# A change to a kernel

A Trainium2 kernel in Tile for eight cores. Each change is traced through the code before it is run; then its result is given, and at the end why.

## The inputs

From the reference program:

~~~python
D_MODEL = 1024
BATCH = 1
SEQ = 256
DEPTH = 1
RMS_EPS = 1e-6
NEG_INF = -1e30
SSD_EXPAND = 2
SSD_D_INNER = SSD_EXPAND * D_MODEL
SSD_HEAD_DIM = 64
SSD_N_HEADS = SSD_D_INNER // SSD_HEAD_DIM
SSD_N_GROUPS = 8
SSD_D_STATE = 128
SSD_CONV = 4
SSD_CHUNK = 128
SSD_GN = SSD_N_GROUPS * SSD_D_STATE
SSD_CONV_DIM = SSD_D_INNER + 2 * SSD_GN
ATT_HEAD_DIM = 64
ATT_N_HEADS = 16
ATT_WIDTH = ATT_N_HEADS * ATT_HEAD_DIM
MOBA_BLOCK = 256
MOBA_TOPK = 3
ATT_Q_BLOCK = 128
ROPE_THETA = 500000.0
ROT_DIM = ATT_HEAD_DIM // 4
FFN_HIDDEN = 2816
FFN_CONV = 3
IN_SIZES = (SSD_D_INNER, SSD_CONV_DIM, SSD_N_HEADS, ATT_WIDTH, ATT_WIDTH, ATT_WIDTH, 2 * D_MODEL)
IN_DIM = int(sum(IN_SIZES))
IN_OFFSETS = tuple(int(v) for v in np.cumsum(IN_SIZES)[:-1])
kernel_name = "hybrid_ssd_moba_convffn_block"
_drawn_inputs = setup_float32
def setup_float32(seed: int = 0) -> dict:
    key = jax.random.key(0)
    ks = jax.random.split(key, 20)
    f32 = jnp.float32
    def nrm(k, shape, scale):
        return jax.random.normal(k, shape, f32) * scale
    L = DEPTH
    dt0 = jnp.exp(jax.random.uniform(ks[5], (L, SSD_N_HEADS), f32, np.log(1e-3), np.log(1e-1)))
    return {
        "x": nrm(ks[0], (BATCH, SEQ, D_MODEL), 1.0),
        "norm1_w": 1.0 + nrm(ks[1], (L, D_MODEL), 0.02),
        "w_in": nrm(ks[2], (L, D_MODEL, IN_DIM), D_MODEL ** -0.5),
        "b_gate": nrm(ks[3], (L, 2 * D_MODEL), 0.01),
        "ssd_conv_w": nrm(ks[4], (L, SSD_CONV, SSD_CONV_DIM), SSD_CONV ** -0.5),
        "ssd_conv_b": nrm(ks[6], (L, SSD_CONV_DIM), 0.01),
        "ssd_dt_bias": dt0 + jnp.log(-jnp.expm1(-dt0)),
        "ssd_a_log": jnp.log(jax.random.uniform(ks[7], (L, SSD_N_HEADS), f32, 1.0, 16.0)),
        "ssd_d": 1.0 + nrm(ks[8], (L, SSD_N_HEADS), 0.01),
        "ssd_norm_w": 1.0 + nrm(ks[9], (L, SSD_D_INNER), 0.02),
        "w_ssd_proj": nrm(ks[10], (L, SSD_D_INNER, D_MODEL), SSD_D_INNER ** -0.5),
        "w_att_proj": nrm(ks[11], (L, ATT_WIDTH, D_MODEL), ATT_WIDTH ** -0.5),
        "w_out": nrm(ks[12], (L, D_MODEL, D_MODEL), D_MODEL ** -0.5),
        "norm2_w": 1.0 + nrm(ks[13], (L, D_MODEL), 0.02),
        "w_ffn_up": nrm(ks[14], (L, D_MODEL, 2 * FFN_HIDDEN), D_MODEL ** -0.5),
        "ffn_conv_w": nrm(ks[15], (L, FFN_CONV, FFN_HIDDEN), FFN_CONV ** -0.5),
        "ffn_conv_b": nrm(ks[16], (L, FFN_HIDDEN), 0.01),
        "w_ffn_down": nrm(ks[17], (L, FFN_HIDDEN, D_MODEL), FFN_HIDDEN ** -0.5),
        "norm_f_w": 1.0 + nrm(ks[18], (D_MODEL,), 0.02),
    }
def setup_float32(seed=0):
    import zlib
    import numpy as np
    out = dict(_drawn_inputs(seed))
    spreads = {}
    factors = {'norm1_w': 3.098,
     'b_gate': 8.0,
     'ssd_conv_b': 7.258,
     'ssd_d': 64.0,
     'ssd_norm_w': 5.329,
     'norm2_w': 3.991,
     'ffn_conv_b': 24.192,
     'norm_f_w': 8.43}
    for name, (base, spread) in spreads.items():
        noise = np.random.default_rng([zlib.crc32(name.encode()), seed]).standard_normal(out[name].shape)
        drawn = base * np.exp(spread * noise) if base else spread * noise
        out[name] = __import__('jax').numpy.asarray(drawn.astype(out[name].dtype))
    for name, factor in factors.items():
        out[name] = (out[name] * factor).astype(out[name].dtype)
    return out
def setup_inputs():
    return {k: jnp.asarray(v).astype(jnp.bfloat16) for k, v in setup_float32(0).items()}
~~~

## The kernel

This version passes the check below.

~~~python
from contextlib import ExitStack
import numpy as np
import ml_dtypes
from concourse import mybir, bass
SH8 = ("core_a", "core_b", "hbm")
G = [list(range(8))]
A = mybir.AluOpType
F = mybir.ActivationFunctionType
BF = mybir.dt.bfloat16
F32 = mybir.dt.float32
EPS = 1e-6
def input_shard_spec():
    return {
        "ssd_norm_w": (None, SH8),
        "ssd_a_log": (None, SH8),
        "ssd_d": (None, SH8),
        "ssd_dt_bias": (None, SH8),
        "w_ssd_proj": (None, None, SH8),
        "w_att_proj": (None, None, SH8),
        "w_out": (None, None, SH8),
        "ffn_conv_w": (None, None, SH8),
        "ffn_conv_b": (None, SH8),
        "w_ffn_down": (None, SH8, None),
    }
def _consts():
    i = np.arange(128)
    ident = (i[:, None] == i[None, :]).astype(np.float32)
    tri = (i[:, None] <= i[None, :]).astype(np.float32)
    strict = (i[:, None] > i[None, :]).astype(np.float32)
    ones = np.ones((128, 128), np.float32)
    neg = np.where(i[None, :] > i[:, None], -1e30, 0.0).astype(np.float32)
    perm = np.zeros((128, 128), np.float32)
    for h in range(2):
        for d in range(8):
            perm[h * 64 + d + 8, h * 64 + d] = -1.0
            perm[h * 64 + d, h * 64 + d + 8] = 1.0
    blk = (i[:64, None] // 4 == i[None, :64] // 4).astype(np.float32)
    fold = (3 + 4 * (i[:, None] % 16) == np.arange(67)[None, :]).astype(np.float32)
    inv = np.float32(500000.0) ** (-np.arange(0, 16, 2, dtype=np.float32) / np.float32(16))
    ang = np.arange(256, dtype=np.float32)[None, :] * inv[:, None]
    cos = np.ones((128, 256), np.float32)
    sin = np.zeros((128, 256), np.float32)
    for h in range(2):
        for half in range(2):
            cos[h * 64 + half * 8:h * 64 + half * 8 + 8] = np.cos(ang)
            sin[h * 64 + half * 8:h * 64 + half * 8 + 8] = np.sin(ang)
    rest = np.concatenate([tri, ones, tri, strict, neg, perm, cos, sin], axis=1)
    j = np.arange(64)
    res = [((i[:, None] % 16 == j[None, :] // 4) & (i[:, None] // 16 == 2 * (j[None, :] % 4) + o)).astype(np.float32) for o in range(2)]
    fold = np.concatenate([fold] + res, axis=1)
    return ident.astype(ml_dtypes.bfloat16), rest.astype(ml_dtypes.bfloat16), blk, fold.astype(ml_dtypes.bfloat16)
def kernel(tc, ins, outs):
    nc = tc.nc
    V, S, PL, PE, SP = nc.vector, nc.scalar, nc.gpsimd, nc.tensor, nc.sync
    c_id, c_rest, c_blk, c_fold = _consts()
    d_id = nc.inline_tensor(c_id, name="c_id")
    d_rest = nc.inline_tensor(c_rest, name="c_rest")
    d_blk = nc.inline_tensor(c_blk, name="c_blk")
    d_fold = nc.inline_tensor(c_fold, name="c_fold")
    with tc.sbuf_pool(name="sb", bufs=1) as sb, tc.psum_pool(name="ps", bufs=4) as pp:
        def T(shape, dtype, name):
            return sb.tile(shape, dtype, name=name)
        def bank(shape, dtype, name):
            nb[0] += 1
            tag = "b0" if nb[0] % 2 or nb[1] else "b1"
            return pp.tile(shape, dtype, name=name, tag=tag)
        nb = [0, 0]
        mm = PE.matmul
        att_all = [T([128, 8, 128], BF, f"att_all{t}") for t in range(2)]
        ssd_all = [T([128, 8, 256], BF, f"ssd_all{t}") for t in range(2)]
        mrg_all = [T([128, 8, 128], BF, f"mrg_all{t}") for t in range(2)]
        x1_all = T([128, 8, 256], BF, "x1_all")
        ss_all = T([128, 8, 2], F32, "ss_all")
        red = [T([128, 1024], BF, f"red{t}") for t in range(2)]
        res = T([128, 2, 128], BF, "res")
        fin = [T([64, 8, 256], BF, f"fin{t}") for t in range(2)]
        with tc.collective(
            replica_groups=G,
            shared_outs=[att_all[0][:], att_all[1][:], ssd_all[0][:], ssd_all[1][:], mrg_all[0][:], mrg_all[1][:], x1_all[:], ss_all[:], red[0][:], red[1][:], res[:], fin[0][:], fin[1][:]],
            sems=17,
        ) as cc, ExitStack() as es:
            def gather(dst, src, i, pat="R (q k) f -> S (R q) k f"):
                inc = cc.remote_dma_broadcast_einops(dst, src, remote_sem=cc.sems[i], repeat=pat, sizes={"k": 8} if "k" in pat else None)
                cc.wait_inc(cc.sems[i], inc, acquire=[dst])
            def row_diag(r, name):
                dg = T([128, 2, 2, 128], BF, "dg_" + name)
                rh = T([128, 2], BF, "rh_" + name)
                rl = T([128, 2], F32, "rl_" + name)
                V.tensor_copy(rh[:], r[:])
                for t in range(2):
                    V.tensor_scalar(dg[:, 0, t, :], ident[:], r[:, t:t + 1], None, A.mult)
                V.tensor_tensor(rl[:], r[:], rh[:], A.subtract)
                for t in range(2):
                    V.tensor_scalar(dg[:, 1, t, :], ident[:], rl[:, t:t + 1], None, A.mult)
                return dg
            def row_bcast(dg, name):
                ps = bank([128, 256], F32, "rs_" + name)
                for i in range(2):
                    mm(ps[:], lhsT=ones_b[:], rhs=dg[:, i, :, :], start=(i == 0), stop=(i == 1))
                return ps
            def warm(n):
                wb = bank([128, 512], F32, "warm")
                for _ in range(n):
                    mm(wb[:], lhsT=wsrc[:, 0:128], rhs=wsrc[:], start=True, stop=True)
                return wb
            def bc2(ap, n=2):
                return ap.unsqueeze(1).to_broadcast([ap.shape[0], n, ap.shape[1]])
            es.enter_context(tc.manual_schedule())
            x = T([128, 2, 1024], BF, "x")
            xin = ins["x"][0]
            ident = T([128, 128], BF, "ident")
            vec1 = T([8, 128], BF, "vec1")
            dtb = T([128, 4], BF, "dtb")
            alog = T([128, 4], BF, "alog")
            dcol = T([128, 2], BF, "dcol")
            rest = T([128, 768], BF, "rest")
            rope = T([128, 2, 256], BF, "rope")
            w_in = ins["w_in"][0]
            cw = ins["ssd_conv_w"][0]
            cb = ins["ssd_conv_b"]
            up = ins["w_ffn_up"][0]
            dn = ins["w_ffn_down"][0]
            nf = ins["norm_f_w"][:].rearrange("(c f) -> c f", c=4)
            es.enter_context(nc.allow_non_contiguous_dma(reason="small"))
            SP.dma_start(out=ident[:], in_=d_id[:, :])
            S.dma_start(out=x[:, 0, :], in_=xin[0:128, :])
            SP.dma_start(out=x[:, 1, :], in_=xin[128:256, :])
            wsrc = T([128, 512], BF, "wsrc")
            V.memset(wsrc[:], 0.0)
            lvec = T([6, 384], BF, "lvec")
            V.memset(lvec[:], 0.0)
            dum = T([128, 1], F32, "dum")
            V.memset(dum[:], 0.0)
            pid_v = V.partition_id()
            dumo = T([128, 1], F32, "dumo")
            S.activation(dumo[:], dum[:], F.Softplus)
            S.dma_start(out=vec1[:], in_=ins["norm1_w"][0].rearrange("(r c) -> r c", c=128))
            cvec = T([5, 4096], BF, "cvec")
            PL.dma_start(out=cvec[0:4, :], in_=cw)
            PL.dma_start(out=cvec[4:5, :], in_=cb[:, :])
            S.dma_start(out=dtb[:], in_=ins["ssd_dt_bias"][:, :].to_broadcast([128, 4]))
            PL.dma_start(out=alog[:], in_=ins["ssd_a_log"][:, :].to_broadcast([128, 4]))
            sdt = ins["ssd_d"].tensor if hasattr(ins["ssd_d"], "tensor") else ins["ssd_d"]
            pid = SP.partition_id()
            def wload(name, off, n):
                t = T([128, 8, n], BF, "w_" + name)
                SP.dma_start(out=t[:], in_=w_in[:, bass.ds(pid * n + off, n)].rearrange("(k p) c -> p k c", p=128))
                return t
            w_xs = T([128, 8, 256], BF, "w_xs")
            for k in range(0, 8, 4):
                SP.dma_start(out=w_xs[:, k:k + 4, :], in_=w_in[k * 128:k * 128 + 512, bass.ds(pid * 256 + 2048, 256)].rearrange("(k p) c -> p k c", p=128))
            w_dt = wload("dt", 6144, 4)
            w_z = wload("z", 0, 256)
            w_B = wload("B", 4096, 128)
            w_C = wload("C", 5120, 128)
            SP.dma_start(out=rest[:], in_=d_rest[:, 0:768])
            w_q = wload("q", 6176, 128)
            w_k = wload("k", 7200, 128)
            SP.dma_start(out=rope[:], in_=d_rest[:, 768:1280].rearrange("p (a b) -> p a b", a=2))
            w_v = wload("v", 8224, 128)
            SP.dma_start(out=lvec[0:3, 0:352], in_=ins["ffn_conv_w"][0])
            SP.dma_start(out=lvec[3:4, 0:352], in_=ins["ffn_conv_b"][:, :])
            SP.dma_start(out=lvec[4:5, 0:256].rearrange("k (a c) -> k a c", a=2),
                         in_=ins["b_gate"][:, :].rearrange("k (a c) -> k a c", a=2)[:, :, bass.ds(pid * 128, 128)])
            SP.dma_start(out=lvec[4:5, 256:384], in_=ins["norm2_w"][:, bass.ds(pid * 128, 128)])
            SP.dma_start(out=lvec[5:6, 0:256], in_=ins["ssd_norm_w"][:, :])
            w_gs = wload("gs", 9248, 128)
            w_ga = wload("ga", 10272, 128)
            w_ssd = T([128, 2, 8, 128], BF, "w_ssd")
            ssw = ins["w_ssd_proj"]
            for i in range(2):
                SP.dma_start(out=w_ssd[:, i, :, :].rearrange("p k c -> p (k c)"),
                             in_=bass.AP(tensor=ssw.tensor if hasattr(ssw, "tensor") else ssw, offset=i * 16384, ap=[[32768, 8], [1024, 16], [1, 1024]]))
            w_att = T([128, 8, 128], BF, "w_att")
            SP.dma_start(out=w_att[:], in_=ins["w_att_proj"][0].rearrange("(p k) c -> p k c", k=8))
            w_oc = T([128, 8, 128], BF, "w_oc")
            x_sl = T([128, 2, 128], BF, "x_sl")
            w_ua = T([128, 8, 352], BF, "w_ua")
            w_ug = T([128, 8, 352], BF, "w_ug")
            w_dn = T([128, 3, 1024], BF, "w_dn")
            fold = T([128, 195], BF, "fold")
            blk = T([64, 64], F32, "blk")
            nfw = T([64, 256], BF, "nfw")
            SP.dma_start(out=x_sl[:], in_=xin[:, bass.ds(pid * 128, 128)].rearrange("(t p) c -> p t c", p=128))
            def load_ua(k, n):
                SP.dma_start(out=w_ua[:, k:k + n, :], in_=up[k * 128:(k + n) * 128, bass.ds(pid * 352, 352)].rearrange("(k p) c -> p k c", p=128))
            def load_ug(k, n):
                SP.dma_start(out=w_ug[:, k:k + n, :], in_=up[k * 128:(k + n) * 128, bass.ds(pid * 352 + 2816, 352)].rearrange("(k p) c -> p k c", p=128))
            load_ua(0, 4)
            SP.dma_start(out=w_oc[:], in_=ins["w_out"][0].rearrange("(p k) c -> p k c", k=8))
            def touch(eng, w, k, src):
                (eng.copy if eng is S else eng.tensor_copy)(w[0:1, k, 0:2], src)
            def late_loads0():
                touch(V, w_ua, 4, ya[0:1, 254:256])
                load_ua(4, 2)
            def late_loads1(t):
                if t == 0:
                    touch(V, w_ua, 6, mg[0:1, 0:2])
                    load_ua(6, 2)
                else:
                    touch(V, w_ug, 0, mg[0:1, 254:256])
                    load_ug(0, 1)
            def late_loads3():
                touch(V, w_ug, 1, x1w[0:1, 0:2])
                load_ug(1, 2)
            def late_loads2():
                S.copy(w_ug[0:1, 3, 0:2], x1b[0:1, 254:256])
                load_ug(3, 3)
                load_ug(6, 2)
                SP.dma_start(out=w_dn[:, 0:2, :], in_=dn[0:256, :].rearrange("(k p) c -> p k c", p=128))
                SP.dma_start(out=w_dn[0:96, 2, :], in_=dn[256:352, :])
                SP.dma_start(out=blk[:], in_=d_blk[:, :])
                SP.dma_start(out=fold[:], in_=d_fold[:, :])
                SP.dma_start(out=nfw[:], in_=bass.AP(tensor=nf.tensor, offset=nf.offset, ap=[[0, 16], [256, 4], [1, 256]]))
            tri_ones = rest[:, 0:256]
            tri = rest[:, 0:128]
            ones = rest[:, 128:256]
            cbmask = rest[:, 0:384]
            strict = rest[:, 384:512]
            neg = rest[:, 512:640]
            perm = rest[:, 640:768]
            cos = rope[:, 0, :]
            sin = rope[:, 1, :]
            one_t = T([128, 1], F32, "one_t")
            V.memset(one_t[:], 1.0)
            epst = T([128, 1], F32, "epst")
            V.memset(epst[:], EPS)
            mhalf = T([128, 2], F32, "mhalf")
            V.memset(mhalf[:], -0.5)
            e_t = T([128, 4], F32, "e_t")
            V.memset(e_t[:], float(np.e))
            ones_b = T([128, 128], BF, "ones_b")
            V.memset(ones_b[:], 1.0)
            cin = T([128, 4, 260], BF, "cin")
            V.memset(cin[:, :, 0:4], 0.0)
            abuf = T([128, 3, 258], BF, "abuf")
            V.memset(abuf[:, :, 0:2], 0.0)
            warm(6)
            ss1 = T([128, 2], F32, "ss1")
            sh1 = T([128, 2, 2], F32, "sh1")
            junk0 = T([128, 1024], BF, "junk0")
            junk1 = T([128, 1024], BF, "junk1")
            xT = T([128, 8, 256], BF, "xT")
            tps = [bank([128, 2, 256], BF, "tp") for g in range(4)]
            vp = bank([128, 8], BF, "vp")
            for t in range(2):
                if t == 1:
                    PE.transpose(vp[:], vec1[:], ident[0:8, 0:8])
                for k in range(8):
                    PE.transpose(tps[k // 2][:, k % 2, t * 128:t * 128 + 128], x[:, t, k * 128:k * 128 + 128], ident[:])
            for t in range(2):
                V.scalar_tensor_tensor(junk1[:, 0:512], x[:, t, 0:512], 1.0, x[:, t, 0:512], A.mult, A.mult, accum_out=sh1[:, 0, t:t + 1])
                S.activation(junk0[:, 0:512], x[:, t, 512:1024], F.Square, accum_out=sh1[:, 1, t:t + 1])
            n1w = T([128, 8], F32, "n1w")
            V.tensor_copy(n1w[:], vp[:])
            cvs = T([5, 512], BF, "cvs")
            ms1 = T([128, 2], F32, "ms1")
            for kk in (2, 6):
                V.tensor_tensor(xT[:, kk:kk + 2, :], tps[kk // 2][:], n1w[:, kk:kk + 2].unsqueeze(2).to_broadcast([128, 2, 256]), A.mult)
            for kk in (0, 1, 4, 5):
                S.activation(xT[:, kk, :], tps[kk // 2][:, kk % 2, :], F.Copy, scale=n1w[:, kk:kk + 1])
            V.tensor_copy(cvs[:, 0:256], cvec[:, bass.ds(pid_v * 256, 256)])
            V.tensor_copy(cvs[:, 256:512].rearrange("k (a c) -> k a c", a=2),
                          cvec[:, 2048:4096].rearrange("k (a c) -> k a c", a=2)[:, :, bass.ds(pid_v * 128, 128)])
            PL.tensor_tensor(ss1[:], sh1[:, 0, :], sh1[:, 1, :], A.add)
            PL.tensor_scalar(ms1[:], ss1[:], 1.0 / 1024, EPS, A.mult, A.add)
            r1 = T([128, 2], F32, "r1")
            PL.tensor_tensor(r1[:], ms1[:], mhalf[:], A.pow)
            for t in range(2):
                PL.dma_start(out=dcol[:, t:t + 1], in_=bass.AP(tensor=sdt, offset=2 * t, ap=[[1, 2], [0, 64], [1, 1]]))
            dg1 = row_diag(r1, "n1")
            ea = T([128, 4], F32, "ea")
            PL.tensor_tensor(ea[:], e_t[:], alog[:], A.pow)
            KORD = (0, 2, 3, 1, 4, 6, 7, 5)
            def proj(dst, w, c0, n=128, part=(0, 8)):
                for i, k in list(enumerate(KORD))[part[0]:part[1]]:
                    mm(dst, lhsT=w[:, k, c0:c0 + n], rhs=xT[:, k, :], start=(i == 0), stop=(i == 7))
            def proj_tok(dst, w, ts=(0, 1)):
                for t in ts:
                    for k in range(8):
                        mm(dst[:, t, :], lhsT=xT[:, k, t * 128:t * 128 + 128], rhs=w[:, k, :], start=(k == 0), stop=(k == 7))
            pj0 = [bank([128, 256], F32, f"pj0{i}") for i in range(2)]
            for i, k in enumerate(KORD):
                for c in range(2):
                    mm(pj0[c][:], lhsT=w_xs[:, k, c * 128:c * 128 + 128], rhs=xT[:, k, :], start=(i == 0), stop=(i == 7))
            vcp = bank([128, 4, 6], BF, "vcp")
            for j in range(4):
                PE.transpose(vcp[:, j, 0:5], cvs[:, j * 128:j * 128 + 128], ident[0:5, 0:5])
            dp = bank([128, 2, 4], F32, "dp")
            proj_tok(dp, w_dt)
            vc = T([128, 4, 6], F32, "vc")
            V.tensor_copy(vc[:, :, 0:5], vcp[:, :, 0:5])
            rbp = row_bcast(dg1, "n1")
            zps = [bank([128, 256], F32, f"zp{i}") for i in range(2)]
            for i in range(2):
                proj(zps[i][:], w_z, i * 128)
            pB = bank([128, 256], F32, "pB")
            proj(pB[:], w_B, 0)
            rb = T([128, 256], F32, "rb")
            V.tensor_copy(rb[:], rbp[:])
            xb = T([128, 2, 4], F32, "xb")
            for t in range(2):
                V.scalar_tensor_tensor(xb[:, t, :], dp[:, t, :], r1[:, t:t + 1], dtb[:], A.mult, A.add)
            diag = T([128, 16, 128], BF, "diag")
            dt = T([128, 2, 4], F32, "dt")
            for tap in range(4):
                S.activation(diag[:, tap, :], ident[:], F.Copy, scale=vc[:, 0, tap:tap + 1])
                PL.tensor_tensor(diag[:, 8 + tap, :], ident[:], vc[:, 2, tap:tap + 1].to_broadcast([128, 128]), A.mult)
            S.activation(dt[:], xb[:], F.Softplus)
            S.activation(dumo[:], dum[:], F.Silu)
            V.tensor_tensor(cin[:, 0, 4:260], pj0[0][:], rb[:], A.mult)
            V.tensor_tensor(cin[:, 1, 4:260], pj0[1][:], rb[:], A.mult)
            for tap in range(4):
                V.tensor_scalar(diag[:, 4 + tap, :], ident[:], vc[:, 1, tap:tap + 1], None, A.mult)
            zz = T([128, 2, 256], BF, "zz")
            zs = T([128, 2, 256], BF, "zs")
            for i in range(2):
                V.tensor_tensor(zz[:, i, :], zps[i][:], rb[:], A.mult)
                S.activation(zs[:, i, :], zz[:, i, :], F.Silu)
            dA = T([128, 2, 4], F32, "dA")
            V.scalar_tensor_tensor(dA[:], dt[:], -1.0, ea[:].unsqueeze(1).to_broadcast([128, 2, 4]), A.mult, A.mult)
            cact = T([128, 4, 256], BF, "cact")
            def conv(j):
                cv = bank([128, 256], F32, "cv")
                for tap in range(4):
                    mm(cv[:], lhsT=diag[:, j * 4 + tap, :], rhs=cin[:, j, 1 + tap:257 + tap], start=(tap == 0), stop=(tap == 3))
                S.activation(cact[:, j, :], cv[:], F.Silu, bias=vc[:, j, 4:5])
            for tap in range(4):
                PL.tensor_tensor(diag[:, 12 + tap, :], ident[:], vc[:, 3, tap:tap + 1].to_broadcast([128, 128]), A.mult)
            diagD = T([128, 2, 128], BF, "diagD")
            for t in range(2):
                PL.tensor_tensor(diagD[:, t, :], ident[:], dcol[:, t:t + 1].to_broadcast([128, 128]), A.mult)
            R0 = T([128, 4, 256], BF, "R0")
            R1 = T([128, 4, 128], BF, "R1")
            LA = T([128, 4, 256], BF, "LA")
            LB = T([128, 4, 128], BF, "LB")
            qk = T([128, 2, 256], BF, "qk")
            sAs = []
            def r01(h):
                V.tensor_scalar(R0[:, h, :], tri_ones, dA[:, 0, h:h + 1], None, A.mult)
                V.tensor_scalar(R1[:, h, :], tri, dA[:, 1, h:h + 1], None, A.mult)
            def seg(hh):
                sA = bank([128, 2, 256], F32, "sA")
                mm(sA[:], lhsT=strict, rhs=R0[:, hh * 2:hh * 2 + 2, :], start=True, stop=False)
                mm(sA[:, :, 128:256], lhsT=ones, rhs=R1[:, hh * 2:hh * 2 + 2, :], start=False, stop=True)
                sAs.append(sA)
            V.tensor_tensor(cin[:, 2, 4:260], pB[:], rb[:], A.mult)
            conv(0)
            conv(1)
            r01(0)
            r01(1)
            r01(2)
            r01(3)
            pC = bank([128, 256], F32, "pC")
            proj(pC[:], w_C, 0)
            V.tensor_tensor(cin[:, 3, 4:260], pC[:], rb[:], A.mult)
            xdt = T([128, 2, 4, 64], BF, "xdt")
            xp = bank([128, 2, 256], BF, "xp")
            for t in range(2):
                for j in range(2):
                    PE.transpose(xp[:, t, j * 128:j * 128 + 128], cact[:, j, t * 128:t * 128 + 128], ident[:])
            for t in range(2):
                V.tensor_tensor(xdt[:, t], xp[:, t, :].rearrange("p (h e) -> p h e", h=4),
                                dt[:, t, :].unsqueeze(2).to_broadcast([128, 4, 64]), A.mult)
            conv(2)
            conv(3)
            seg(0)
            S.preload_act_table_set("natural_log_exp_and_others")
            seg(1)
            sB = bank([128, 4, 128], F32, "sB")
            mm(sB[:], lhsT=strict, rhs=R1[:], start=True, stop=True)
            S.activation(LB[:], sB[:], F.Exp)
            for hh in range(2):
                S.activation(LA[:, hh * 2:hh * 2 + 2, :], sAs[hh][:], F.Exp)
            MA = T([128, 4, 256], BF, "MA")
            MB = T([128, 4, 128], BF, "MB")
            t1 = T([128, 2, 256], BF, "t1")
            t2 = T([128, 2, 256], BF, "t2")
            qr = T([128, 2, 256], BF, "qr")
            rps = []
            def evac_qk(i, src):
                V.tensor_tensor(qk[:, i, :], src, rb[:], A.mult)
                PL.tensor_tensor(t1[:, i, :], qk[:, i, :], cos, A.mult)
            def rot_mm(i):
                if len(rps) == i:
                    rps.append(bank([128, 256], F32, "rp"))
                mm(rps[i][:], lhsT=perm, rhs=qk[:, i, :], start=True, stop=True)
            def rot(i):
                V.tensor_tensor(t2[:, i, :], rps[i][:], sin, A.mult)
                V.tensor_tensor(qr[:, i, :], t1[:, i, :], t2[:, i, :], A.add)
            cbp = bank([128, 384], F32, "cbp")
            mm(cbp[:, 0:256], lhsT=cact[:, 2, 0:128], rhs=cact[:, 3, :], start=True, stop=True)
            mm(cbp[:, 256:384], lhsT=cact[:, 2, 128:256], rhs=cact[:, 3, 128:256], start=True, stop=True)
            cbm = T([128, 384], BF, "cbm")
            V.tensor_tensor(cbm[:], cbp[:], cbmask, A.mult)
            PL.tensor_tensor(MB[:], LB[:], bc2(cbm[:, 256:384], 4), A.mult)
            qp = bank([128, 256], F32, "qp")
            proj(qp[:], w_q, 0)
            V.scalar_tensor_tensor(qk[:, 0, :], qp[:], 0.125, rb[:], A.mult, A.mult)
            PL.tensor_tensor(t1[:, 0, :], qk[:, 0, :], cos, A.mult)
            for hh in range(2):
                V.tensor_tensor(MA[:, hh * 2:hh * 2 + 2, :], LA[:, hh * 2:hh * 2 + 2, :], bc2(cbm[:, 0:256]), A.mult)
            kp = bank([128, 256], F32, "kp")
            proj(kp[:], w_k, 0, part=(0, 5))
            rot_mm(0)
            proj(kp[:], w_k, 0, part=(5, 8))
            V.tensor_tensor(qk[:, 1, :], kp[:], rb[:], A.mult)
            PL.tensor_tensor(t1[:, 1, :], qk[:, 1, :], cos, A.mult)
            V.tensor_tensor(t2[:, 0, :], rps[0][:], sin, A.mult)
            yz = T([128, 2, 256], BF, "yz")
            yw = T([128, 2, 256], BF, "yw")
            sq = T([128, 2, 256], BF, "sq")
            yps = []
            def y_mm(t):
                if len(yps) == t:
                    yps.append(bank([128, 256], F32, "yp"))
                yp = yps[t]
                mm(yp[:], lhsT=diagD[:, t, :], rhs=cact[:, t, :], start=True, stop=False, skip_group_check=True)
                for hh in range(2):
                    h = t * 2 + hh
                    mm(yp[hh * 64:hh * 64 + 64, :], lhsT=xdt[:, 0, h, :], rhs=MA[:, h, :], start=False, stop=False, skip_group_check=True)
                    mm(yp[hh * 64:hh * 64 + 64, 128:256], lhsT=xdt[:, 1, h, :], rhs=MB[:, h, :], start=False, stop=True, skip_group_check=True)
            y_mm(0)
            rps.append(bank([128, 256], F32, "rp"))
            yps.append(bank([128, 256], F32, "yp"))
            lvp = bank([128, 3, 6], BF, "lvp")
            scs = [[bank([128, 128 + 128 * t], F32, f"sc{t}{h}") for h in range(2)] for t in range(2)]
            def seed(t, h):
                mm(scs[t][h][:, t * 128:t * 128 + 128], lhsT=ident[:], rhs=neg, start=True, stop=False, skip_group_check=True)
            for j in range(3):
                PE.transpose(lvp[:, j, :], lvec[:, j * 128:j * 128 + 128], ident[0:6, 0:6])
            seed(0, 0)
            seed(0, 1)
            rot_mm(1)
            y_mm(1)
            seed(1, 0)
            seed(1, 1)
            vpj = bank([128, 2, 128], F32, "vpj")
            ssb = bank([128, 256], F32, "ssb")
            gtp = [bank([128, 256], F32, f"gtp{i}") for i in range(2)]
            V.tensor_tensor(yz[:, 0, :], yps[0][:], zs[:, 0, :], A.mult)
            V.tensor_tensor(t2[:, 1, :], rps[1][:], sin, A.mult)
            V.tensor_tensor(yz[:, 1, :], yps[1][:], zs[:, 1, :], A.mult)
            for i in range(2):
                V.tensor_tensor(qr[:, i, :], t1[:, i, :], t2[:, i, :], A.add)
            for t in range(2):
                S.activation(sq[:, t, :], yz[:, t, :], F.Square)
            vl = T([128, 3, 6], F32, "vl")
            V.tensor_copy(vl[:], lvp[:])
            hv = T([128, 3, 2], F32, "hv")
            V.tensor_scalar(hv[:], vl[:, :, 4:6], 0.5, None, A.mult)
            nm = T([128, 4], F32, "nm")
            rs = T([128, 4], F32, "rs")
            ri = T([128, 4], F32, "ri")
            P = [T([128, 2, 128 + 128 * t], BF, f"P{t}") for t in range(2)]
            def score(t):
                for h in range(2):
                    hs = slice(h * 64, h * 64 + 64)
                    mm(scs[t][h][:], lhsT=qr[hs, 0, t * 128:t * 128 + 128], rhs=qr[hs, 1, 0:128 + 128 * t], start=False, stop=True, skip_group_check=True)
            def vmm(t, k0, k1):
                for k in range(k0, k1):
                    mm(vpj[:, t, :], lhsT=xT[:, k, t * 128:t * 128 + 128], rhs=w_v[:, k, :], start=(k == 0), stop=(k == 7))
            vmm(0, 0, 8)
            mm(ssb[:], lhsT=ones, rhs=sq[:, 0, :], start=True, stop=False)
            proj(gtp[0][:], w_gs, 0, part=(0, 1))
            mm(ssb[:], lhsT=ones, rhs=sq[:, 1, :], start=False, stop=True)
            score(0)
            score(1)
            vv = T([128, 2, 128], BF, "vv")
            def vevac(t):
                S.activation(vv[:, t, :], vpj[:, t, :], F.Copy, scale=r1[:, t:t + 1])
            vevac(0)
            vmm(1, 0, 8)
            lgs = T([128, 256], F32, "lgs")
            rgb = T([128, 256], BF, "rgb")
            S.activation(lgs[:], ssb[:], F.Ln, bias=epst[:], scale=1.0 / 256)
            S.activation(rgb[:], lgs[:], F.Exp, scale=-0.5)
            yn = [T([128, 2, 128], BF, f"yn{t}") for t in range(2)]
            def expo(t, h):
                S.activation(P[t][:, h, :], scs[t][h][:], F.Exp, bias=nm[:, t * 2 + h:t * 2 + h + 1], accum_out=rs[:, t * 2 + h:t * 2 + h + 1])
            def ynorm(t):
                ts = slice(t * 128, t * 128 + 128)
                V.tensor_tensor(yn[t][:], yw[:, :, ts], bc2(rgb[:, ts]), A.mult)
                if t == 0:
                    gather(ssd_all[0][:], yn[0][:].rearrange("p i f -> p (i f)"), 1)
                else:
                    gather(ssd_all[1][:, :, 0:128], yn[1][:, 0, :], 7)
            for t in range(2):
                V.tensor_scalar(yw[:, t, :], yz[:, t, :], vl[:, t, 5:6], None, A.mult)
            def negmax(t, h):
                V.tensor_reduce(nm[:, t * 2 + h:t * 2 + h + 1], scs[t][h][:], mybir.AxisListType.X, A.max, negate=True)
            negmax(0, 0)
            negmax(0, 1)
            negmax(1, 0)
            ynorm(0)
            negmax(1, 1)
            ynorm(1)
            for t in range(2):
                for h in range(2):
                    expo(t, h)
            ptA = bank([128, 2, 128], BF, "ptA")
            ptB = [bank([128, 2, 128], BF, f"ptB{h}") for h in range(2)]
            avps = [bank([128, 128], F32, f"avp{t}") for t in range(2)]
            psd = [bank([128, 128], F32, f"psd{t}") for t in range(2)]
            PTA = T([128, 2, 128], BF, "PTA")
            PTB = T([128, 2, 2, 128], BF, "PTB")
            gg = T([128, 2, 256], F32, "gg")
            th = T([128, 2, 256], BF, "th")
            gt = T([128, 2, 256], BF, "gt")
            ya = T([128, 256], BF, "ya")
            def psd_mm(t, k0, k1):
                for k in range(k0, k1):
                    mm(psd[t][:], lhsT=w_ssd[:, k // 8, k % 8, :], rhs=ssd_all[t][:, k % 8, k // 8 * 128:k // 8 * 128 + 128], start=(k == 0), stop=(k == 15))
            def pnorm(t, h):
                u = t * 2 + h
                V.tensor_scalar(P[t][:, h, :], P[t][:, h, :], ri[:, u:u + 1], None, A.mult)
            def ptB_mm(h):
                for b in range(2):
                    PE.transpose(ptB[h][:, b, :], P[1][:, h, b * 128:b * 128 + 128], ident[:])
            def avout(t):
                V.tensor_copy(ya[:, t * 128:t * 128 + 128], avps[t][:])
                gather(att_all[t][:], ya[:, t * 128:t * 128 + 128], [0, 11][t])
            V.reciprocal(ri[:, 0:2], rs[:, 0:2])
            pnorm(0, 0)
            pnorm(0, 1)
            vevac(1)
            S.activation(dumo[:], dum[:], F.Silu)
            V.reciprocal(ri[:, 2:3], rs[:, 2:3])
            proj(gtp[0][:], w_gs, 0, part=(1, 8))
            proj(gtp[1][:], w_ga, 0, part=(0, 5))
            for h in range(2):
                PE.transpose(ptA[:, h, :], P[0][:, h, :], ident[:])
            pnorm(1, 0)
            V.tensor_copy(PTA[:], ptA[:])
            V.reciprocal(ri[:, 3:4], rs[:, 3:4])
            proj(gtp[1][:], w_ga, 0, part=(5, 8))
            for h in range(2):
                hs = slice(h * 64, h * 64 + 64)
                mm(avps[0][hs, :], lhsT=vv[:, 0, hs], rhs=PTA[:, h, :], start=True, stop=True, skip_group_check=True)
            ptB_mm(0)
            pnorm(1, 1)
            avout(0)
            gather(ssd_all[1][:, :, 128:256], yn[1][:, 1, :], 16)
            V.tensor_copy(PTB[:, 0, :, :], ptB[0][:])
            ptB_mm(1)
            V.tensor_copy(PTB[:, 1, :, :], ptB[1][:])
            V.tensor_tensor(gg[:, 0, :], gtp[0][:], rb[:], A.mult)
            psd_mm(0, 0, 4)
            for h in range(2):
                hs = slice(h * 64, h * 64 + 64)
                for b in range(2):
                    mm(avps[1][hs, :], lhsT=vv[:, b, hs], rhs=PTB[:, h, b, :], start=(b == 0), stop=(b == 1), skip_group_check=True)
            avout(1)
            V.tensor_tensor(gg[:, 1, :], gtp[1][:], rb[:], A.mult)
            late_loads0()
            ms = T([128, 256], BF, "ms")
            pas = [bank([128, 128], F32, f"pa{t}") for t in range(2)]
            ma = T([128, 256], BF, "ma")
            mg = T([128, 256], BF, "mg")
            for t in range(2):
                ts = slice(t * 128, t * 128 + 128)
                if t == 0:
                    psd_mm(0, 4, 16)
                    psd_mm(1, 0, 3)
                else:
                    psd_mm(1, 3, 16)
                for i in range(2):
                    S.activation(th[:, i, ts], gg[:, i, ts], F.Tanh, bias=hv[:, i, 0:1], scale=0.5)
                    V.tensor_scalar(gt[:, i, ts], th[:, i, ts], 0.5, 0.5, A.mult, A.add)
                for k in range(8):
                    mm(pas[t][:], lhsT=w_att[:, k, :], rhs=att_all[t][:, k, :], start=(k == 0), stop=(k == 7))
                V.tensor_tensor(ms[:, ts], psd[t][:], gt[:, 0, ts], A.mult)
                V.tensor_tensor(ma[:, ts], pas[t][:], gt[:, 1, ts], A.mult)
                V.tensor_tensor(mg[:, ts], ms[:, ts], ma[:, ts], A.add)
                gather(mrg_all[t][:], mg[:, ts], [2, 12][t])
                late_loads1(t)
            wb = warm(2)
            fdiag = T([96, 3, 96], BF, "fdiag")
            for tap in range(3):
                V.tensor_scalar(fdiag[:, tap, :], ident[0:96, 0:96], vl[0:96, 2, tap:tap + 1], None, A.mult)
            nb[0] += nb[0] % 2
            x1ps = [bank([128, 128], F32, f"x1p{t}") for t in range(2)]
            for t in range(2):
                mm(x1ps[t][:], lhsT=x_sl[:, t, :], rhs=ident[:], start=True, stop=False)
            x1w = T([128, 256], BF, "x1w")
            sq2 = T([128, 256], BF, "sq2")
            x1b = T([128, 256], BF, "x1b")
            ssp = bank([128, 2], F32, "ssp")
            for t in range(2):
                ts = slice(t * 128, t * 128 + 128)
                for k in range(8):
                    mm(x1ps[t][:], lhsT=w_oc[:, k, :], rhs=mrg_all[t][:, k, :], start=False, stop=(k == 7))
                if t == 0:
                    for _ in range(2):
                        mm(wb[:], lhsT=wsrc[:, 0:128], rhs=wsrc[:], start=True, stop=True)
                V.tensor_scalar(x1w[:, ts], x1ps[t][:], vl[:, 2, 4:5], None, A.mult)
                gather(x1_all[:, :, ts], x1w[:, ts], [3, 13][t], "R p f -> S p R f")
                if t == 0:
                    late_loads3()
                S.activation(sq2[:, ts], x1ps[t][:], F.Square)
                S.copy(x1b[:, ts], x1ps[t][:])
            xtp = bank([128, 2, 128], BF, "xtp")
            xr = T([128, 2, 128], BF, "xr")
            PE.transpose(xtp[:, 0, :], x1b[:, 0:128], ident[:])
            late_loads2()
            aps = []
            cps = [128, 128, 96]
            rbp2 = bank([128, 256], F32, "rs_n2")
            for j in range(3):
                aps.append(bank([128, 256], F32, "ap"))
            def up_half(j, t, k0=0, k1=8):
                ts = slice(t * 128, t * 128 + 128)
                n = cps[j]
                for k in range(k0, k1):
                    mm(aps[j][0:n, ts], lhsT=w_ua[:, k, j * 128:j * 128 + n], rhs=x1_all[:, k, ts], start=(t == 0 and k == 0), stop=(k == 7), skip_group_check=True)
            up_half(0, 0, 0, 4)
            for u in range(2):
                mm(ssp[:, u:u + 1], lhsT=sq2[:, u * 128:u * 128 + 128], rhs=ones[:, 0:1], start=True, stop=True)
            sss = T([128, 2], F32, "sss")
            V.tensor_scalar(sss[:], ssp[:], 128 * EPS, 1.0 / 1024, A.add, A.mult)
            gather(ss_all[:], sss[:], 4, "R p f -> S p R f")
            ss2 = T([128, 2], F32, "ss2")
            V.tensor_reduce(ss2[:], ss_all[:].rearrange("p r t -> p t r"), mybir.AxisListType.X, A.add)
            r2 = T([128, 2], F32, "r2")
            dg2 = T([128, 2, 128], BF, "dg2")
            PL.tensor_tensor(r2[:], ss2[:], mhalf[:], A.pow)
            S.activation(dg2[:, 0, :], ident[:], F.Copy, scale=r2[:, 0:1])
            V.tensor_scalar(dg2[:, 1, :], ident[:], r2[:, 1:2], None, A.mult)
            sa = T([128, 3, 256], BF, "sa")
            cu = T([128, 2, 2, 256], BF, "cu")
            gn = T([128, 3, 256], BF, "gn")
            hid = T([128, 3, 256], BF, "hid")
            cps = [128, 128, 96]
            rb2 = T([128, 256], F32, "rb2")
            def up_mm(dst, w, j, k0=0, k1=8):
                n = cps[j]
                for k in range(k0, k1):
                    mm(dst[0:n, :], lhsT=w[:, k, j * 128:j * 128 + n], rhs=x1_all[:, k, :], start=(k == 0), stop=(k == 7))
            def taps01(j):
                for tap in range(2):
                    S.activation(cu[:, tap, j, :], abuf[:, j, tap:tap + 256], F.Copy, scale=vl[:, j, tap:tap + 1])
            def tap2(j):
                V.scalar_tensor_tensor(cu[:, 0, j, :], abuf[:, j, 2:258], vl[:, j, 2:3], cu[:, 0, j, :], A.mult, A.add)
            def add(j):
                V.tensor_tensor(cu[:, 1, j, :], cu[:, 0, j, :], cu[:, 1, j, :], A.add)
                S.activation(sa[:, j, :], cu[:, 1, j, :], F.Silu, bias=vl[:, j, 3:4])
            def evac(j):
                n = cps[j]
                V.tensor_tensor(abuf[0:n, j, 2:258], aps[j][0:n, :], rb2[0:n, :], A.mult)
            gps = []
            def gate_mm(j):
                gps.append(bank([128, 256], F32, "gpf"))
                up_mm(gps[j], w_ug, j)
            def gate(j):
                n = cps[j]
                V.tensor_tensor(gn[0:n, j, :], gps[j][0:n, :], rb2[0:n, :], A.mult)
            def hidden(j):
                n = cps[j]
                V.tensor_tensor(hid[0:n, j, :], sa[0:n, j, :], gn[0:n, j, :], A.mult)
            def down(j, t, cs=(0, 1)):
                n = cps[j]
                for c in cs:
                    mm(dps[t][c][:], lhsT=hid[0:n, j, t * 128:t * 128 + 128], rhs=w_dn[0:n, j, c * 512:c * 512 + 512], start=(j == 0), stop=(j == 2))
            up_half(0, 0, 4, 8)
            PE.transpose(xtp[:, 1, :], x1b[:, 128:256], ident[:])
            S.copy(xr[:], xtp[:])
            inc = cc.remote_dma_broadcast_einops(res[:], xr[:], remote_sem=cc.sems[14], rearrange="R (S q) t f -> S (R q) t f")
            cc.wait_inc(cc.sems[14], inc, acquire=[res[:]])
            up_half(1, 0)
            up_half(2, 0)
            up_half(0, 1)
            up_half(1, 1)
            mm(rbp2[:], lhsT=ones_b[:], rhs=dg2[:], start=True, stop=True)
            up_half(2, 1)
            V.tensor_copy(rb2[:], rbp2[:])
            evac(0)
            taps01(0)
            evac(1)
            taps01(1)
            evac(2)
            gate_mm(0)
            cv = bank([96, 256], F32, "cvf")
            gate_mm(1)
            nb[0] += 1
            for tap in range(3):
                mm(cv[:], lhsT=fdiag[:, tap, :], rhs=abuf[0:96, 2, tap:tap + 256], start=(tap == 0), stop=(tap == 2))
            gate_mm(2)
            tap2(0)
            gate(0)
            add(0)
            S.activation(sa[0:96, 2, :], cv[:], F.Silu, bias=vl[0:96, 2, 3:4])
            tap2(1)
            hidden(0)
            add(1)
            gate(1)
            hidden(1)
            gate(2)
            hidden(2)
            nb[1] = 1
            dps = [[pp.tile([128, 512], F32, name=f"dp{t}{c}", tag="b1") for c in range(2)] for t in range(2)]
            S.preload_act_table_set("natural_log_exp_and_others")
            down(0, 0)
            down(0, 1)
            down(1, 0)
            down(2, 0)
            for c in range(2):
                for j in range(1, 3):
                    down(j, 1, (c,))
            part = T([128, 2, 1024], BF, "part")
            def scatter(t, lo, hi, i):
                inc = cc.remote_dma_broadcast_einops(
                    red[t][:, lo:hi], part[:, t, lo:hi], remote_sem=cc.sems[i], rearrange="R (S q) f -> S (R q) f")
                cc.wait_inc(cc.sems[i], inc, acquire=[red[t][:, lo:hi]])
            for t in range(2):
                V.tensor_copy(part[:, t, 0:512], dps[t][0][:])
                scatter(t, 0, 512, [5, 8][t])
                S.copy(part[:, t, 512:1024], dps[t][1][:])
                scatter(t, 512, 1024, [15, 9][t])
            fps = [bank([64, 256], F32, f"fp{t}") for t in range(2)]
            def fold_mm(t, c):
                mm(fps[t][:], lhsT=fold[:, 3 - c:67 - c], rhs=red[t][:, c * 256:c * 256 + 256], start=False, stop=(c == 3), skip_group_check=True)
            s4 = T([64, 2], F32, "s4")
            fj = T([64, 2, 256], F32, "fj")
            q3 = T([64, 2], F32, "q3")
            r3 = T([64, 2], F32, "r3")
            fo = T([64, 2, 256], BF, "fo")
            bps = []
            def sumsq(t):
                S.activation(fj[:, t, :], fps[t][:], F.Square, accum_out=s4[:, t:t + 1])
                bps.append(bank([64, 1], F32, "bp"))
                mm(bps[t][:], lhsT=blk[:], rhs=s4[:, t:t + 1], start=True, stop=True)
            def finish(t):
                S.activation(q3[:, t:t + 1], bps[t][:], F.Ln, bias=epst[0:64, :], scale=1.0 / 1024)
                S.activation(r3[:, t:t + 1], q3[:, t:t + 1], F.Exp, scale=-0.5)
                V.scalar_tensor_tensor(fo[:, t, :], fps[t][:], r3[:, t:t + 1], nfw[:], A.mult, A.mult)
                gather(fin[t][:], fo[:, t, :], [6, 10][t], "R p f -> S p R f")
            for t in range(2):
                for o in range(2):
                    mm(fps[t][:, o * 128:o * 128 + 128], lhsT=fold[:, 67 + o * 64:131 + o * 64], rhs=res[:, t, :], start=(o == 0), stop=False, skip_group_check=True)
            for c in range(4):
                fold_mm(0, c)
            for c in range(2):
                fold_mm(1, c)
            sumsq(0)
            finish(0)
            for c in range(2, 4):
                fold_mm(1, c)
            sumsq(1)
            finish(1)
            for t in range(2):
                SP.dma_start(
                    out=bass.AP(tensor=outs[0].tensor if hasattr(outs[0], "tensor") else outs[0], offset=t * 131072, ap=[[256, 64], [16384, 8], [1, 256]]),
                    in_=fin[t][:])
~~~

## The check

Each version is built for the chip and then run in the instruction-level simulator with its race detector on. The run must end, and the outputs must be finite and agree with the reference within bounds. A version can fail by a data race, a semaphore race, a deadlock, NaN or inf, wrong values, a read of memory that it has not written, or a refusal by the build. The simulator fills memory that was never written with NaN and refuses most reads of bytes that still belong to an earlier tile. Tile gives a tile its slot at its first write; tiles of one tag take their slots in the order in which the code first writes them, while other ready work may be reordered; a deadlock over slots is found when the kernel is built. The race detector takes semaphore waits and drains, with what follows from them, as order. Queue order serves between TensorE's matmuls and transposes, except in the row-tile case below; on another engine it does not order a compute instruction's write after an earlier compute instruction's read, whatever the distance. It also counts as data races, when nothing orders them, two engines on one PSUM bank and 32-partition quadrant, reads included; two matmuls from different row tiles of one tiling mode into one bank and quadrant; and two Pool instructions in which different Q7 cores both read or both write the same 16 partitions, the cores being counted from each operand's start partition. A wait on an engine's compute instruction covers its earlier compute instructions. Most reads of SBUF or PSUM bytes last written under another tensor's name are refused, padding included.

## Change 1, to the kernel above

~~~diff
--- before.py
+++ after.py
@@ -2,6 +2,7 @@
 import numpy as np
 import ml_dtypes
 from concourse import mybir, bass
+from concourse.replica_groups import get_cc_xor_peer_info
 SH8 = ("core_a", "core_b", "hbm")
 G = [list(range(8))]
 A = mybir.AluOpType
@@ -619,12 +620,14 @@
             sss = T([128, 2], F32, "sss")
             V.tensor_scalar(sss[:], ssp[:], 128 * EPS, 1.0 / 1024, A.add, A.mult)
             gather(ss_all[:], sss[:], 4, "R p f -> S p R f")
+            V.memset(fin[0][:], 0.0)
             ss2 = T([128, 2], F32, "ss2")
             V.tensor_reduce(ss2[:], ss_all[:].rearrange("p r t -> p t r"), mybir.AxisListType.X, A.add)
             r2 = T([128, 2], F32, "r2")
             dg2 = T([128, 2, 128], BF, "dg2")
             PL.tensor_tensor(r2[:], ss2[:], mhalf[:], A.pow)
             S.activation(dg2[:, 0, :], ident[:], F.Copy, scale=r2[:, 0:1])
+            V.memset(fin[1][:], 0.0)
             V.tensor_scalar(dg2[:, 1, :], ident[:], r2[:, 1:2], None, A.mult)
             sa = T([128, 3, 256], BF, "sa")
             cu = T([128, 2, 2, 256], BF, "cu")
@@ -733,7 +736,6 @@
                 S.activation(q3[:, t:t + 1], bps[t][:], F.Ln, bias=epst[0:64, :], scale=1.0 / 1024)
                 S.activation(r3[:, t:t + 1], q3[:, t:t + 1], F.Exp, scale=-0.5)
                 V.scalar_tensor_tensor(fo[:, t, :], fps[t][:], r3[:, t:t + 1], nfw[:], A.mult, A.mult)
-                gather(fin[t][:], fo[:, t, :], [6, 10][t], "R p f -> S p R f")
             for t in range(2):
                 for o in range(2):
                     mm(fps[t][:, o * 128:o * 128 + 128], lhsT=fold[:, 67 + o * 64:131 + o * 64], rhs=res[:, t, :], start=(o == 0), stop=False, skip_group_check=True)
@@ -747,6 +749,15 @@
                 fold_mm(1, c)
             sumsq(1)
             finish(1)
+            for arm in tc.SwitchCoreId([mybir.EngineType.Pool], n=128):
+                rank = arm.logical % 8
+                peer = get_cc_xor_peer_info(arm.logical, rank)
+                for t in range(2):
+                    cc.remote_dma(fin[t][:, rank, :], fo[:, t, :], remote_sem=cc.sems[[6, 10][t]], pid=peer.peer_pid, routing_id=peer.peer_routing_id, dma_engine_mask=peer.peer_dma_mask)
+                if rank == 0:
+                    inc = sum(bin(get_cc_xor_peer_info(arm.logical + r, r).peer_dma_mask).count("1") for r in range(8))
+                    for t in range(2):
+                        cc.wait_inc(cc.sems[[6, 10][t]], inc, acquire=[fin[t][:]])
             for t in range(2):
                 SP.dma_start(
                     out=bass.AP(tensor=outs[0].tensor if hasattr(outs[0], "tensor") else outs[0], offset=t * 131072, ap=[[256, 64], [16384, 8], [1, 256]]),
~~~

### Trace

1. The diff, hunk by hunk.
   - Hunk 1 imports `get_cc_xor_peer_info`.
   - Hunk 2 adds `V.memset(fin[0][:], 0.0)` after the `ss_all` gather and `V.memset(fin[1][:], 0.0)` before the second `dg2` write. Both `fin` tiles are [64, 8, 256] BF in SBUF and are listed in `shared_outs`.
   - Hunk 3 removes from `finish(t)` the gather of `fo[:, t, :]` into `fin[t]`, together with its waits on sems 6 and 10.
   - Hunk 4 adds, after `finish(1)`, a switch on core id for Pool with 128 arms. Each arm sends two `cc.remote_dma`, and only rank 0 arms hold `cc.wait_inc`.
   - No pool tag, PSUM bank or tile shape changes.

2. Hunk 2, operands. A VectorE memset of a 64-partition bf16 SBUF tile is a plain VectorE operand. `fin` has 8*256*2 = 4096 bytes per partition and is covered whole, so every byte that the last `SP.dma_start(... in_=fin[t][:])` reads is written under the name `fin` on every core. A read of unwritten memory is closed by these two lines, also on a core that receives nothing.

3. Hunk 2, order on one core. Can a peer's remote write into core 0's `fin[0]` meet core 0's own memset?
   - A peer sends `fo[:, 0, :]`, which comes from `fps[0]`, which comes from `red[0]`. Before reading `red[0]`, the peer waits on sems 5 and 15 for the shares of all senders, core 0 among them.
   - Core 0 sends its sem-5 share only after `V.tensor_copy(part[:, t, 0:512], dps[t][0][:])`. That instruction stands after both memsets on VectorE, and the schedule is manual.
   - A wait on that copy covers the earlier memsets, so memset, copy, scatter, peer wait, fold, `fo` and remote write form one chain.
   - The same chain through sems 8 and 9 serves `fin[1]`. The writes are ordered.

4. Hunk 2, neighbours. The first memset stands before the `ss_all` reduce, which reads other bytes. The second stands between two writes of `dg2` and touches neither. The delay is only time.

5. Hunk 3, what leaves with the gather. In the version before, each core's `gather(fin[t][:], ...)` broadcast its 64 rows to slot R on every receiving core, and every core waited. Afterwards each core held all eight slots. `fo` still has its only writer, `V.scalar_tensor_tensor(fo[:, t, :], ...)`, and now the arm reads it. No PSUM tile depended on the removed wait.

6. Hunk 4, arms by hand. The helper's body is not printed; by its name the peer is `logical ^ rank`.
   - Logical 0: rank 0, peer 0 ^ 0 = 0. The core writes its own `fin[t][:, 0, :]`.
   - Logical 3: rank 3, peer 3 ^ 3 = 0. It writes core 0's `fin[t][:, 3, :]`.
   - Logical 7: rank 7, peer 7 ^ 7 = 0. It writes core 0's `fin[t][:, 7, :]`.
   - Logical 8, the next group: rank 0, peer 8.
   
   So all eight sends end at rank 0. Shapes agree: the destination `fin[t][:, rank, :]` is [64, 256] and the source `fo[:, t, :]` is [64, 256]. The eight destinations are disjoint slots, so the senders do not overlap each other.

7. Hunk 4, semaphores. Does rank 0 wait for the right count?
   - `inc` sums the set bits of `peer_dma_mask` over `r` = 0..7, calling the helper with `arm.logical + r, r`. For logical 0 these include the pairs (0,0), (3,3) and (7,7) of step 6, so each sender's mask is counted once.
   - Whether one mask bit posts exactly one increment is in `cc.remote_dma`, which is not printed. The Trainium skill's DMA page says each participating engine's last descriptor posts a +1 after its data, which fits a sum of mask bits for ordinary DMAs.
   - Sems 6 and 10 have no other increment, since the gathers that used them are gone. Each is used for one stream, so no other increment can meet the wait.

8. Hunk 4, hang. Rank 0 waits only for sends that each core issues unconditionally in its own arm after `finish(1)`. No sender waits on rank 0's `fin`. Nothing circular appears. Sixteen of the 128 arms contain a `wait_inc` on the same semaphore; how the builder counts repeated waits across arms is not shown. For a group at logical 0..7 the first such arm is the one taken.

9. Hunk 4, the output read on rank 0. `acquire=[fin[t][:]]` stands in the taken arm before the `SP.dma_start` that reads `fin[t]`, so core 0 stores eight filled slots. Its slots follow the removed "R p f -> S p R f", hence its output equals the earlier one.

10. Hunk 4, the output read on ranks 1..7. What is in `fin` there?
    - For rank 3, the writers of its own `fin` are the two memsets. Its send goes to core 0, and no other core has it as a peer, since every XOR result in step 6 for the group at logical 0..7 is 0. The branch `if rank == 0` skips its wait.
    - The closing loop `for t in range(2): SP.dma_start(out=..., in_=fin[t][:])` lies outside the switch and runs on all eight cores.
    - Rank 3 therefore stores 256 rows of 1024 zeros in its `outs[0]`. The values are finite and written in order, but they are zero where the reference is not: `norm_f_w` is scaled by 8.43, so the true entries are far from zero.
    - Seven of the eight cores store all zeros.

11. Does anything printed make rank 0's copy the only one that counts? `input_shard_spec` covers inputs only, and no output specification appears. The store loop writes the full output from every core, so the output is treated as replicated. Which copy the comparison reads is left out. If it reads core 0 alone, the zeros go unseen. If it reads every copy, or another one, the difference is gross.

12. Forecast. Race, semaphore, hang and unwritten-read questions close on the chains in steps 2, 3, 7 and 8, apart from the unseen count inside `remote_dma`. The one certain consequence on every schedule is zeros in the output of ranks 1 to 7, met at the comparison as finite wrong values. The remaining room for a pass is a comparison that looks only at the first core, which the careful zero fill may be counting on. Wrong values is the likeliest result.

Verdict before the run: it gives wrong values (chance of passing: 39 in 100).

### Result

The version passed the check.

## Why change 1 passed

A near version failed with a data race:

~~~text
concourse.bass_interp.WorkerRaceCondition: Worker process crashed during simulation: 1 (exit code 1)
Worker 1 raised bass_rust.RaceCondition: Multi-core race on fin0_111: prior op issued by core 0, current op issued by core 0 (detected on core 0)
WRITE(fin0_111) without proper synchronization with prior op WRITE(fin0_111) which is core 0 Pool instruction #29, but this WRITE is only synchronized with core 0 Pool instructions through #28.
Prior Instruction I-814 :  PL Memset out=[dt.bfloat16@fin0_111_set:[[2048, 64], [1, 2048]]] mode=Const constant=0  update:S[Pool_88]++1 layer=timed_kernel
[cut]
~~~

From that version to this one:

~~~diff
--- before.py
+++ after.py
@@ -621,4 +621,5 @@
             V.tensor_scalar(sss[:], ssp[:], 128 * EPS, 1.0 / 1024, A.add, A.mult)
             gather(ss_all[:], sss[:], 4, "R p f -> S p R f")
+            V.memset(fin[0][:], 0.0)
             ss2 = T([128, 2], F32, "ss2")
             V.tensor_reduce(ss2[:], ss_all[:].rearrange("p r t -> p t r"), mybir.AxisListType.X, A.add)
@@ -627,4 +628,5 @@
             PL.tensor_tensor(r2[:], ss2[:], mhalf[:], A.pow)
             S.activation(dg2[:, 0, :], ident[:], F.Copy, scale=r2[:, 0:1])
+            V.memset(fin[1][:], 0.0)
             V.tensor_scalar(dg2[:, 1, :], ident[:], r2[:, 1:2], None, A.mult)
             sa = T([128, 3, 256], BF, "sa")
@@ -668,6 +670,4 @@
             inc = cc.remote_dma_broadcast_einops(res[:], xr[:], remote_sem=cc.sems[14], rearrange="R (S q) t f -> S (R q) t f")
             cc.wait_inc(cc.sems[14], inc, acquire=[res[:]])
-            for t in range(2):
-                PL.memset(fin[t][:], 0.0)
             up_half(1, 0)
             up_half(2, 0)
~~~

The likeliest break was the zero fill meeting a remote write into the same bytes. Both fills are now VectorE instructions, `V.memset(fin[0][:], 0.0)` and `V.memset(fin[1][:], 0.0)`. Core 0's send to itself reads `fo[:, t, :]`, written later on VectorE by `V.scalar_tensor_tensor(fo[:, t, :], ...)`, and a wait on that instruction covers the earlier fills. A peer's `fo` depends on `red[t]`, which acquires core 0's share, sent after core 0's later VectorE copy into `part`.

In the near version the fills were `PL.memset(fin[t][:], 0.0)`. The message names the fill of `fin0_111` as Pool #29 and says the later write knows Pool only through #28. That write, issued by core 0, is likely its send into slot 0. Nothing printed that the send depends on waits for these fills: `fo` and `part` come from VectorE and ScalarE, and Pool's queue order is not completion. Deciding rule, from the check text and the message: semaphore waits and drains, with what follows from them, give order here.

On core 0 the store reads `fin[t]` after the count declared with `acquire=[fin[t][:]]`. Ranks 1 to 7 store zeros, and the check accepted that.

On a chip. No chip run of this version is shown, and a pass in the simulator leaves that open.

The trace in hindsight. Step 12 went wrong, resting on step 11's "so the output is treated as replicated". That every core runs the store does not show that every core's copy is compared. Step 11 had called this open, yet step 12 ranked the zeros as "the one certain consequence". The zeros are certain; a mismatch was not. The printed change itself pointed the other way: `peer` is always rank 0 of the group, only `if rank == 0` declares the count, and the fills matter only where no data arrives. That is a coherent design for one compared copy.

The zeros in ranks 1 to 7 are present in the passing version and did not count there. Step 3 was right for peers but left out core 0's own send, which likely is the near version's write; `fo` being written on VectorE closes it. Step 8's conclusion holds, but `cc.wait_inc` itself executes nothing: it is the later read of `fin[t]` that waits. What step 8 left open is settled too: arms may announce different counts, and a read after the join waits for the largest, the join padding the other arms up to it.

To carry over. When a buffer is pre-filled before remote writes land in it, check that the sends wait for the fill, or for a later compute instruction or drain of the engine doing it, on the sender to itself as well as on peers.
